# A change to a kernel

A Trainium2 kernel in Tile for eight cores. Each change is traced through the code before it is run; then its result is given, and at the end why.

## The inputs

From the reference program:

~~~python
D_MODEL = 1024
BATCH = 1
SEQ = 1024
DEPTH = 1
N_META = 16
CHUNK = 64
PAD_FRONT = CHUNK - N_META
N_BRANCH = 3
BRANCH_WIDTH = D_MODEL
NORM_EPS = 1e-6
DT_MIN = 0.001
DT_MAX = 0.1
SSD_HEAD_DIM = 64
SSD_HEADS = BRANCH_WIDTH // SSD_HEAD_DIM
SSD_WIDTH = SSD_HEADS * SSD_HEAD_DIM
SSD_GROUPS = 2
SSD_STATE = 128
SSD_CONV = 4
SSD_XBC = SSD_WIDTH + 2 * SSD_GROUPS * SSD_STATE
SC_WIDTH = BRANCH_WIDTH
SC_CONV = 3
DN_HEAD_DIM = 128
DN_HEADS = BRANCH_WIDTH // DN_HEAD_DIM
DN_WIDTH = DN_HEADS * DN_HEAD_DIM
DN_CONV = 4
IN_SIZES = (
    SSD_WIDTH,
    SSD_XBC,
    SSD_HEADS,
    SC_WIDTH,
    SC_WIDTH,
    SC_WIDTH,
    SC_WIDTH,
    3 * DN_WIDTH,
    DN_WIDTH,
    DN_HEADS,
    DN_HEADS,
    N_BRANCH * D_MODEL,
)
IN_WIDTH = sum(IN_SIZES)
kernel_name = "hybrid_ssd_shortconv_gdn_block"
_first_inputs = setup_float32
_narrow_inputs = setup_float32
~~~

The reference program's inputs, by name, type and shape, before any split over the cores:

~~~text
x: bfloat16 [1, 1024, 1024]
meta_tokens: bfloat16 [16, 1024]
norm_pre: bfloat16 [1, 1024]
norm_post: bfloat16 [1, 1024]
w_in: bfloat16 [1, 1024, 13856]
ssd_conv_w: bfloat16 [1, 4, 1536]
ssd_conv_b: bfloat16 [1, 1536]
ssd_dt_bias: bfloat16 [1, 16]
ssd_a_log: bfloat16 [1, 16]
ssd_d: bfloat16 [1, 16]
ssd_norm: bfloat16 [1, 1024]
sc_conv_w: bfloat16 [1, 3, 1024]
dn_conv_w: bfloat16 [1, 4, 3072]
dn_dt_bias: bfloat16 [1, 8]
dn_a_log: bfloat16 [1, 8]
dn_norm: bfloat16 [1, 128]
w_branch: bfloat16 [1, 3, 1024, 1024]
w_out: bfloat16 [1, 1024, 1024]
~~~

## The kernel

This version passes the check below. Parts that the changes do not touch are left out, as marked.

~~~python
import ml_dtypes
import numpy as np
from concourse import bass, mybir
F32 = mybir.dt.float32
BF = mybir.dt.bfloat16
ACT = mybir.ActivationFunctionType
OP = mybir.AluOpType
GROUPS = [list(range(8))]
C = 104
NC_ = 5
PT = C * NC_
OWN = PT // 8
OH = OWN + 3
HB = 4 * OWN
D = 1024
EPS = 1e-6
NCH = 2 * NC_
LEVELS = [1, 2, 4, 8, 16, 32, 64]
OFF = dict(z=0, x=1024, B=2048, C=2304, dt=2560, scb=2576, scc=3600, sch=4624, scg=5648,
           q=6672, k=7696, v=8720, dnz=9744, b=10768, a=10776, gate=10784)
def input_shard_spec():
    return {}
# ... lines 23 to 26 left out
    lev = []
    for b in LEVELS:
        same = (s // (2 * b)) == (l // (2 * b))
        lev.append((same & ((s // b) % 2 == 1) & ((l // b) % 2 == 0)) | (s == l))
    lev = np.stack(lev, axis=1).astype(np.float32)
# ... lines 32 to 37 left out
def kernel(tc, ins, outs):
# ... lines 39 to 53 left out
    with tc.sbuf_pool(name="big", bufs=1) as big, tc.sbuf_pool(name="cst", bufs=1) as cst, \
            tc.sbuf_pool(name="wk", bufs=2) as wk, \
            tc.psum_pool(name="psA", bufs=1) as psA, tc.psum_pool(name="psG", bufs=4) as psG:
        def ctile(shape, dt, name):
            return cst.tile(shape, dt, name=name)
        def pg(shape, dt=F32):
            return psG.tile(shape, dt, name="g", tag="g")
        XG, WB0, WB1, WB2, WO, SM = 16384, 33024, 49408, 65792, 82176, 98560
        def btile(shape, dt, name, off):
            return big.tile(shape, dt, name=name, offset=off)
# ... lines 64 to 85 left out
        slots = {nm: 2048 * i for i, nm in enumerate(("k", "q", "v", "x", "scc", "sch", "dnz", "z"))}
        slots.update({nm: 2048 * i for i, nm in enumerate(("scb", "scg", "g0", "g1"))})
        def load_w(nm, col, after=None):
            wt[nm] = wg2 if nm == "g2" else btile([128, 8, 128], BF, f"w_{nm}", slots[nm])
            if after is not None:
                nc.vector.tensor_copy(wt[nm][:, 0, 0:1], after)
            nc.sync.dma_start(out=wt[nm][:], in_=w_in[0, :, bass.ds(col, 128)].rearrange("(k p) c -> p k c", p=128))
# ... lines 93 to 100 left out
        CW = ("q", "k", "v", "x", "s")
# ... lines 102 to 131 left out
        post = {"k": kq[:, 0, :], "q": kq[:, 1, :]}
        for nm in ("v", "x", "B", "C"):
            post[nm] = ctile([128, 2 * PT], BF, f"p_{nm}")[:]
        rsm = ctile([OWN, 8, 2, 4], F32, "rsm")
        def pview(nm, p):
            return post[nm][:, p * PT:(p + 1) * PT].rearrange("p (r t) -> p r t", r=8)
# ... lines 138 to 142 left out
        def gather(p):
            cc.remote_dma_broadcast_einops(xg[p][:].rearrange("p r k t -> p r (k t)"),
                                           xs[p][:].rearrange("p k t -> p (k t)"),
                                           remote_sem=cc.sems[p], repeat="R p c -> S p R c")
            cc.wait_inc(cc.sems[p], 16, acquire=[xg[p][:]])
        for p in range(2):
            xn = btile([OH, D], BF, f"xn{p}", WO + 4096 + 2048 * p)
            ss = wk.tile([OH, 1], F32, name="ssx", tag="ssx")
            nc.scalar.activation(xn[:], xo[p][:], ACT.Square, accum_out=ss[:])
            nc.vector.tensor_scalar(ss[:], ss[:], 1.0 / D, EPS, OP.mult, OP.add)
            rs = wk.tile([OH, 1], F32, name="rsx", tag="rsx")
# ... lines 154 to 184 left out
        for hf in range(2):
# ... lines 186 to 194 left out
        for n in range(4):
            for k in range(5):
                if n < 2:
                    nc.scalar.activation(dgb[:, n, k, :], ident[:], ACT.Copy, scale=cwbf[:, n, k:k + 1])
        def own_bc(p):
            ps = pg([128, 4, OH])
            for n in range(4):
                for k in range(8):
                    nc.tensor.matmul(ps[:, n, :], lhsT=wbc[:, k, 128 * n:128 * n + 128], rhs=xc[p][:, k, :],
                                     start=k == 0, stop=k == 7, skip_group_check=True)
            hb_ = btile([128, 4, OH], BF, f"bch{p}", WB2 + 15104)
            nc.scalar.activation(hb_[:], ps[:], ACT.Copy)
            def second():
                pc = pg([128, 4, OWN])
                for n in range(4):
                    for k in range(5):
                        nc.tensor.matmul(pc[:, n, :], lhsT=dgb[:, n, k, :], rhs=hb_[:, n, k:k + OWN] if k < 4 else ones[:, 0:OWN],
                                         start=k == 0, stop=k == 4, skip_group_check=True)
                th = btile([128, 4, OWN], BF, f"bct{p}", WB2 + 15648)
                nc.scalar.activation(th[:], pc[:], ACT.Tanh)
                inc = 0
                for i, nm in enumerate(("B", "C")):
                    snd = btile([128, 2, 4, OWN], BF, f"s{nm}{p}", WB2 + 8192 + 1056 * (2 * p + i))
                    for q in range(2):
                        nc.vector.scalar_tensor_tensor(snd[:, q], th[:, 2 * i + q, :].unsqueeze(1).to_broadcast([128, 4, OWN]),
                                                       1.0, pc[:, 2 * i + q, :].unsqueeze(1).to_broadcast([128, 4, OWN]),
                                                       OP.add, OP.mult)
                    inc += cc.remote_dma_broadcast_einops(pview(nm, p), snd[:].rearrange("p a b t -> p (a b t)"),
                                                          remote_sem=cc.sems[8 + p], rearrange="R p (S t) -> S p R t")
                cc.wait_inc(cc.sems[8 + p], inc, acquire=[pview(nm, p) for nm in ("B", "C")])
            return second
        taps = dict(q=4, k=4, v=4, x=5, s=3)
        cwf = ctile([128, 5, 8], F32, "cwf")
        dg = {}
        def diag(names):
            n0, n1 = 0, len(names)
            pcw = pg([128, 5, 8], BF)
            for n in range(n0, n1):
# ... lines 233 to 249 left out
        m2 = ctile([C, 2, C], BF, "m2")
        lev = ctile([C, len(LEVELS), C], BF, "lev")
        sel = ctile([96, 30], BF, "sel")
        tri = ctile([C, C], F32, "tri")
# ... lines 254 to 257 left out
        nc.sync.dma_start(out=m2[:], in_=t_m2[:, :, :])
        nc.sync.dma_start(out=lev[:], in_=t_lev[:, :, :])
        bias3 = ctile([128, 3], BF, "bias3")
        alog3 = ctile([128, 3], BF, "alog3")
        for t, sname, dname in ((bias3, "ssd_dt_bias", "dn_dt_bias"), (alog3, "ssd_a_log", "dn_a_log")):
            nc.sync.dma_start(out=t[:, 0:2], in_=ins[sname][0:1, bass.ds(pid * 2, 2)].to_broadcast([128, 2]))
            nc.sync.dma_start(out=t[:, 2:3], in_=ins[dname][0:1, bass.ds(pid, 1)].to_broadcast([128, 1]))
        dvec = ctile([128, 1], BF, "dvec")
        for h in range(2):
            nc.sync.dma_start(out=dvec[64 * h:64 * h + 64, :],
                              in_=ins["ssd_d"][0:1, bass.ds(pid * 2 + h, 1)].to_broadcast([64, 1]))
        nc.sync.dma_start(out=snw[:], in_=ins["ssd_norm"][0].rearrange("(r p) -> p r", p=128))
        nc.sync.dma_start(out=dnw[:], in_=ins["dn_norm"][0].rearrange("(p a) -> p a", a=1))
        for nm in ("dnz", "scc", "sch"):
            load_w(nm, pid * 128 + OFF[nm])
        wb = [None] * 3
        def load_big(nm, src, off):
            t = btile([128, 8, D], BF, nm, off)
            for hf in range(4):
                nc.gpsimd.tensor_copy(t[:, 2 * hf, 0:1], post["x"][:, 0:1])
                nc.sync.dma_start(out=t[:, 2 * hf:2 * hf + 2, :],
                                  in_=src[256 * hf:256 * hf + 256, :].rearrange("(k p) c -> p k c", p=128))
            return t
        def load_wb(n, off):
            wb[n] = load_big(f"wb{n}", ins["w_branch"][0, n], off)
        turn = [0]
        def pair(shape=(128, HB)):
            turn[0] ^= 1
            return [psA.tile(list(shape), F32, name="pa", tag=f"pa{turn[0]}{h}") for h in range(2)]
        def proj(nm, p):
            ps = pair()
            w = wt[nm]
            for k in range(8):
                for h in range(2):
                    nc.tensor.matmul(ps[h][:], lhsT=w[:, k, :], rhs=xg[p][:, 4 * h:4 * h + 4, k, :],
                                     start=k == 0, stop=k == 7)
            return ps
        hist = {}
        halo = {}
        def evac(nm, ps, fill_):
            hl = 2 if nm == "s" else 3
            t = wk.tile([128, 3 + PT], BF, name="hist", tag="hist", bufs=3)
            if nm not in halo:
                halo[nm] = ctile([128, 3], BF, f"halo_{nm}")
                nc.vector.memset(t[:, 0:hl], 0.0)
                last = True
            else:
                nc.vector.tensor_copy(t[:, 0:hl], halo[nm][:, 0:hl])
                last = False
            for h in range(2):
                fill_(t[:, hl + h * HB:hl + h * HB + HB], ps[h], h)
            if last:
                nc.vector.tensor_copy(halo[nm][:, 0:hl], t[:, PT:PT + hl])
            return t
        def conv(nm, t):
            hl = 2 if nm == "s" else 3
            ps = pair()
            kk = taps[nm]
            for k in range(kk):
                for h in range(2):
                    nc.tensor.matmul(ps[h][:], lhsT=dg[nm][:, k, :], rhs=t[:, h * HB + k:h * HB + k + HB] if k <= hl else ones[:],
                                     start=k == 0, stop=k == kk - 1)
            return ps
        def silu(o, ps, scale):
            th = wk.tile([128, HB], BF, name="th", tag="th", bufs=3)
            nc.scalar.activation(th[:], ps[:], ACT.Tanh, scale=scale)
            nc.vector.scalar_tensor_tensor(o, th[:], 1.0, ps[:], OP.add, OP.mult)
        def convproj(nm, p):
            ps = proj(nm, p)
            hs = evac(nm, ps, lambda o, q, h: nc.scalar.activation(o, q[:], ACT.Copy))
            def second():
                pc = conv(nm, hs)
                for h in range(2):
                    t0 = p * PT + h * HB
                    silu(post[nm][:, t0:t0 + HB], pc[h], 1.0)
            return second
        zz = {}
        def zproj(nm, p):
            ps = proj(nm, p)
            zz[nm] = wk.tile([128, PT], BF, name=f"zz_{nm}", tag=f"zz_{nm}", bufs=1)
            for h in range(2):
                silu(zz[nm][:, h * HB:h * HB + HB], ps[h], 0.5)
        yb = {nm: [ctile([128, PT], BF, f"y_{nm}{p}") for p in range(2)] for nm in ("ssd", "dn")}
        gs = [None, None]
        def newgs(p):
            gs[p] = wk.tile([128, 8, 4, OWN], BF, name="gs", tag="gs", bufs=1)
        def gates(n, p):
            ps = proj(f"g{n}", p)
            for h in range(2):
                nc.scalar.activation(gs[p][:, 4 * h:4 * h + 4, n, :], ps[h][:].rearrange("p (r t) -> p r t", t=OWN),
                                     ACT.Tanh, scale=0.5)
        def scproj(p):
            csb, bsb, hs = [], [], []
            def scc():
                ps = proj("scc", p)
                for h in range(2):
                    t = wk.tile([128, HB], BF, name="csb", tag="csb")
                    nc.scalar.activation(t[:], ps[h][:], ACT.Copy)
                    csb.append(t)
            def sch():
                ps = proj("sch", p)
                hs.append(evac("s", ps, lambda o, q, h: nc.vector.tensor_tensor(o, q[:], csb[h][:], OP.mult)))
            def scb():
                ps = proj("scb", p)
                for h in range(2):
                    t = wk.tile([128, HB], BF, name="bsb", tag="bsb")
                    nc.scalar.activation(t[:], ps[h][:], ACT.Copy)
                    bsb.append(t)
            def scs():
                pc = conv("s", hs[0])
                for h in range(2):
                    nc.vector.tensor_tensor(csb[h][:], pc[h][:], bsb[h][:], OP.mult)
            def scg():
                ps = proj("scg", p)
                for h in range(2):
                    silu(bsb[h][:], ps[h], 0.5)
                    nc.gpsimd.tensor_tensor(gs[p][:, 4 * h:4 * h + 4, 3, :],
                                            csb[h][:].rearrange("p (r t) -> p r t", t=OWN),
                                            bsb[h][:].rearrange("p (r t) -> p r t", t=OWN), OP.mult)
            return [scc, sch, scb, scs, scg]
        rkk = [ctile([C, NC_, 2], F32, f"rkk{p}") for p in range(2)]
        nrm = [ctile([C, NC_, 2], F32, f"nrm{p}") for p in range(2)]
        s2 = [ctile([C, NC_, 2], F32, f"s2{p}") for p in range(2)]
        br = [ctile([C, NC_], F32, f"br{p}") for p in range(2)]
        br2 = [ctile([C, NC_], F32, f"br2{p}") for p in range(2)]
        ek = [ctile([C, NC_], F32, f"ek{p}") for p in range(2)]
        ec = [ctile([C, NC_], F32, f"ec{p}") for p in range(2)]
        dt2 = [ctile([C, NC_, 2], F32, f"dt2{p}") for p in range(2)]
        def prep(p):
            tl = slice(p * PT, (p + 1) * PT)
            sq = btile([128, 2, PT], BF, f"sq{p}", SM + 4160)
            nc.vector.tensor_tensor(sq[:], kq[:, :, tl], kq[:, :, tl], OP.mult)
            ps = pg([C, NC_, 2])
            for c in range(NC_):
                t0 = c * C
                for i in range(2):
                    nc.tensor.matmul(ps[:, c, i:i + 1], lhsT=sq[:, i, t0:t0 + C], rhs=onesb[:, 0:1],
                                     start=True, stop=True, skip_group_check=True)
            nc.vector.tensor_scalar(s2[p][:], ps[:], EPS, None, OP.add)
            s2f = s2[p][:].rearrange("p c i -> p (c i)")
            nc.gpsimd.tensor_tensor(rkk[p][:].rearrange("p c i -> p (c i)"), s2f, mhalf[0:C, 0, 0:10], OP.pow)
            nc.vector.tensor_tensor(nrm[p][:], s2[p][:], rkk[p][:], OP.mult)
        def prep_b(p):
            cs = slice(p * NC_, (p + 1) * NC_)
            rk = rkk[p][:, :, 0]
            nc.gpsimd.tensor_tensor(br[p][:], beta[:, cs], rk, OP.mult)
            nc.gpsimd.tensor_tensor(br2[p][:], br[p][:], rk, OP.mult)
            nc.gpsimd.tensor_tensor(ek[p][:], erem[:, cs, 2], rk, OP.mult)
            nc.vector.tensor_scalar(ec[p][:], s2[p][:, :, 1], 512.0 * EPS, None, OP.mult)
            nc.gpsimd.tensor_copy(dt2[p][:], sp[:, cs, 0:2])
        S = {}
        st = {}
        def chunk_prep(p, c):
            g = p * NC_ + c
            t0 = g * C
            tl = slice(t0, t0 + C)
            d = st[g] = {}
            pt = pg([C, 4, 128], BF)
            for i, nm in enumerate(("k", "v", "x", "B")):
                tr = nc.tensor.transpose(pt[:, i, :], post[nm][:, tl], ident[:])
                if i == 0:
                    mark[0] = tr
            R2 = wk.tile([C, 256], BF, name="R2", tag="R2", bufs=10)
            kd = wk.tile([C, 128], BF, name="kd", tag="kd", bufs=10)
            xc = wk.tile([C, 2, 64], BF, name="xc", tag="xc", bufs=3)
            xd = wk.tile([C, 2, 64], BF, name="xd", tag="xd", bufs=3)
            bt = wk.tile([C, 128], BF, name="bt", tag="bt", bufs=3)
            nc.vector.tensor_scalar(R2[:, 0:128], pt[:, 1, :], nrm[p][:, c, 0:1], None, OP.mult)
            nc.scalar.activation(R2[:, 128:256], pt[:, 0, :], ACT.Copy, scale=necg[:, g:g + 1])
            nc.scalar.activation(kd[:], pt[:, 0, :], ACT.Copy, scale=ek[p][:, c:c + 1])
            nc.vector.tensor_tensor(xc[:], pt[:, 2, :].rearrange("p (h e) -> p h e", h=2),
                                    dt2[p][:, c, :].unsqueeze(2).to_broadcast([C, 2, 64]), OP.mult)
            nc.scalar.activation(bt[:], pt[:, 3, :], ACT.Copy)
            nc.gpsimd.tensor_tensor(xd[:], xc[:], erem[:, g, 0:2].unsqueeze(2).to_broadcast([C, 2, 64]), OP.mult)
            pb = pg([128, 3, C])
            for i in range(3):
                nc.tensor.matmul(pb[:, i, :], lhsT=sel[:, 3 * g + i:3 * g + i + 1].to_broadcast([96, 128]), rhs=R96[:], start=i == 0, stop=False,
                                 skip_group_check=True)
            ea = wk.tile([128, 3, C], BF, name="ea", tag="ea", bufs=2)
            nc.scalar.activation(ea[:], pb[:], ACT.Exp)
            nc.tensor.matmul(pb[0:C], lhsT=ident[0:C, 0:C], rhs=m2[:, 1, :].unsqueeze(1).to_broadcast([C, 3, C]),
                             start=False, stop=True, skip_group_check=True)
            dec = wk.tile([C, 3, C], BF, name="dec", tag="dec", bufs=2)
            for i in range(3):
                nc.scalar.activation(dec[:, i, :], pb[0:C, i, :], ACT.Exp, bias=ncum[:, g, i:i + 1])
            qe = wk.tile([128, C], BF, name="qe", tag="qe", bufs=10)
            nc.gpsimd.tensor_tensor(qe[:], post["q"][:, tl], ea[:, 2, :], OP.mult)
            ce = wk.tile([128, 2, C], BF, name="ce", tag="ce", bufs=3)
            nc.gpsimd.tensor_tensor(ce[:], post["C"][:, tl].unsqueeze(1).to_broadcast([128, 2, C]), ea[:, 0:2, :], OP.mult)
            dm = wk.tile([C, C], BF, name="dm", tag="dm", bufs=2)
            nc.gpsimd.tensor_tensor(dm[:], dec[:, 2, :], m2[:, 0, :], OP.mult)
            pk = pg([C, 3, C])
            nc.tensor.matmul(pk[:, 0:2, :], lhsT=post["k"][:, tl], rhs=kq[:, :, tl], start=True, stop=True)
            nc.tensor.matmul(pk[:, 2, :], lhsT=post["B"][:, tl], rhs=post["C"][:, tl], start=True, stop=True)
            LT = wk.tile([C, C], BF, name="LT", tag="LT", bufs=10)
            QK = wk.tile([C, C], BF, name="QK", tag="QK", bufs=10)
            nc.vector.scalar_tensor_tensor(LT[:], pk[:, 0, :], br2[p][:, c:c + 1], dm[:], OP.mult, OP.mult)
            nc.vector.scalar_tensor_tensor(QK[:], pk[:, 1, :], rkk[p][:, c, 0:1], dec[:, 2, :], OP.mult, OP.mult)
            ml = wk.tile([C, 2, C], BF, name="ml", tag="ml", bufs=3)
            nc.vector.tensor_tensor(ml[:], dec[:, 0:2, :], pk[:, 2, :].unsqueeze(1).to_broadcast([C, 2, C]), OP.mult)
            d.update(R2=R2, kd=kd, xc=xc, xd=xd, bt=bt, qe=qe, ce=ce, LT=LT, QK=QK, ml=ml)
        def inverse(batches):
            X = [None] * len(batches)
            XT = [None] * len(batches)
            idc = ident[0:C, 0:C]
            for i, b in enumerate(LEVELS):
                lastl = i == len(LEVELS) - 1
                T = []
                for q, gs_ in enumerate(batches):
                    n = len(gs_)
                    pT = pg([C, n, C])
                    mm = nc.tensor.matmul(pT[:], lhsT=idc, rhs=idc.unsqueeze(1).to_broadcast([C, n, C]), start=True,
                                          stop=False, skip_group_check=True)
                    if q == 0:
                        mark[0] = mm
                    for j, g in enumerate(gs_):
                        nc.tensor.matmul(pT[:, j, :], lhsT=st[g]["LT"][:], rhs=idc if X[q] is None else X[q][:, j, :],
                                         start=False, stop=True, skip_group_check=True)
                    t = wk.tile([C, n, C], BF, name="T", tag="T", bufs=3)
                    nc.vector.tensor_tensor(t[:], pT[:], lev[:, i, :].unsqueeze(1).to_broadcast([C, n, C]), OP.mult)
                    T.append(t)
                for q, gs_ in enumerate(batches):
                    n = len(gs_)
                    pXT = pg([C, n, C])
                    for j, g in enumerate(gs_):
                        nc.tensor.matmul(pXT[:, j, :], lhsT=T[q][:, j, :], rhs=idc if X[q] is None else XT[q][:, j, :],
                                         start=True, stop=True, skip_group_check=True)
                    Xn = T[q]
                    if X[q] is not None and not lastl:
                        pX = pg([C, n, C])
                        for j, g in enumerate(gs_):
                            nc.tensor.matmul(pX[:, j, :], lhsT=XT[q][:, j, :], rhs=T[q][:, j, :],
                                             start=True, stop=True, skip_group_check=True)
                        Xn = wk.tile([C, n, C], BF, name="X", tag="X", bufs=4)
                        nc.vector.tensor_copy(Xn[:], pX[:])
                    XTn = wk.tile([C, n, C], BF, name="XT", tag="XT", bufs=4)
                    nc.scalar.activation(XTn[:], pXT[:], ACT.Copy)
                    X[q], XT[q] = Xn, XTn
                yield
            for q, gs_ in enumerate(batches):
                for j, g in enumerate(gs_):
                    st[g]["XT"] = XT[q][:, j, :]
        def gdn_a(p, c):
            g = p * NC_ + c
            d = st[g]
            pu = pg([C, 256])
            mark[0] = nc.tensor.matmul(pu[:], lhsT=d["XT"], rhs=d["R2"][:], start=True, stop=True)
            uw = d["R2"]
            nc.vector.tensor_scalar(uw[:], pu[:], br[p][:, c:c + 1], None, OP.mult)
            pgp = pg([128, 256])
            nc.tensor.matmul(pgp[:, 0:128], lhsT=uw[:, 128:256], rhs=d["kd"][:], start=True, stop=True)
            nc.tensor.matmul(pgp[:, 128:128 + C], lhsT=uw[:, 128:256], rhs=d["QK"][:], start=True, stop=True)
            GT = wk.tile([128, 128], BF, name="GT", tag="GT", bufs=5)
            nc.scalar.activation(GT[:], pgp[:, 0:128], ACT.Copy)
            PTt = wk.tile([128, C], BF, name="PTt", tag="PTt", bufs=5)
            nc.vector.tensor_tensor(PTt[:], pgp[:, 128:128 + C], d["qe"][:], OP.add)
            d.update(GT=GT, PTt=PTt)
        def gdn_b(p, c):
            g = p * NC_ + c
            d = st[g]
            uw = d["R2"]
            first = "b" not in S
            ps = pg([128, 128])
            mark[0] = nc.tensor.matmul(ps[:], lhsT=d["kd"][:], rhs=uw[:, 0:128], start=True, stop=first)
            Sb_old = S.get("b")
            if not first:
                nc.tensor.matmul(ps[:], lhsT=d["GT"][:], rhs=Sb_old[:], start=False, stop=True)
            po = pg([C, 128])
            nc.tensor.matmul(po[:], lhsT=d["QK"][:], rhs=uw[:, 0:128], start=True, stop=first)
            if not first:
                nc.tensor.matmul(po[:], lhsT=d["PTt"][:], rhs=Sb_old[:], start=False, stop=True)
            Sb = wk.tile([128, 128], BF, name="Sb", tag="Sb", bufs=3)
            Sf = wk.tile([128, 128], F32, name="Sf", tag="Sf", bufs=3)
            if first:
                nc.vector.tensor_copy(Sb[:], ps[:])
                nc.vector.tensor_copy(Sf[:], ps[:])
            else:
                nc.vector.scalar_tensor_tensor(Sb[:], S["f"][:], etot[:, g, 2:3], ps[:], OP.mult, OP.add)
                nc.vector.scalar_tensor_tensor(Sf[:], S["f"][:], etot[:, g, 2:3], ps[:], OP.mult, OP.add)
            S["b"], S["f"] = Sb, Sf
            on = wk.tile([C, 128], BF, name="on", tag="on")
            ss = wk.tile([C, 1], F32, name="sso", tag="sso", bufs=4)
            nc.scalar.activation(on[:], po[:], ACT.Square, accum_out=ss[:])
            nc.gpsimd.tensor_scalar(ss[:], ss[:], 4.0 / 128, ec[p][:, c:c + 1], OP.mult, OP.add)
            f = wk.tile([C, 1], F32, name="fo", tag="fo", bufs=4)
            nc.gpsimd.tensor_tensor(f[:], ss[:], mhalf[0:C, 0, 0:1], OP.pow)
            nc.scalar.activation(on[:], po[:], ACT.Copy, scale=f[:])
            d["on"] = on
        def gdn_c(p, c):
            d = st[p * NC_ + c]
            pt = pg([128, C], BF)
            nc.tensor.transpose(pt[:], d["on"][:], ident[0:C, 0:C])
            nc.vector.scalar_tensor_tensor(yb["dn"][p][:, c * C:c * C + C], pt[:], dnh[:],
                                           zz["dnz"][:, c * C:c * C + C], OP.mult, OP.mult)
        def chunk_ssd(p, c):
            g = p * NC_ + c
            t0 = g * C
            d = st[g]
            py = pg([128, C])
            first = "hb" not in S
            for h in range(2):
                hs = slice(64 * h, 64 * h + 64)
                nc.tensor.matmul(py[hs, :], lhsT=d["xc"][:, h, :], rhs=d["ml"][:, h, :], start=True, stop=first,
                                 skip_group_check=True)
                if not first:
                    nc.tensor.matmul(py[hs, :], lhsT=S["hb"][:, hs], rhs=d["ce"][:, h, :], start=False, stop=True,
                                     skip_group_check=True)
            if g < NCH - 1:
                ps = pg([128, 128])
                nc.tensor.matmul(ps[:], lhsT=d["bt"][:], rhs=d["xd"][:].rearrange("p h e -> p (h e)"),
                                 start=True, stop=True)
                hf = wk.tile([128, 128], F32, name="hf", tag="hf", bufs=3)
                hb = wk.tile([128, 128], BF, name="hb", tag="hb", bufs=3)
                if first:
                    nc.vector.tensor_copy(hf[:], ps[:])
                else:
                    for h in range(2):
                        hs = slice(64 * h, 64 * h + 64)
                        nc.vector.scalar_tensor_tensor(hf[:, hs], S["hf"][:, hs], etot[:, g, h:h + 1], ps[:, hs],
                                                       OP.mult, OP.add)
                nc.gpsimd.tensor_copy(hb[:], hf[:])
                S["hb"], S["hf"] = hb, hf
            yv = wk.tile([128, C], BF, name="yv", tag="yv")
            nc.vector.scalar_tensor_tensor(yv[:], post["x"][:, t0:t0 + C], dvf[:], py[:], OP.mult, OP.add)
            nc.vector.tensor_tensor(yb["ssd"][p][:, c * C:c * C + C], yv[:], zz["z"][:, c * C:c * C + C], OP.mult)
        def a2a(nm, p):
            src = gs[p][:].rearrange("p s n t -> p (s n t)") if nm == "gs" else yb[nm][p][:]
            n = 4 if nm == "gs" else 1
            o, sem = r_in[nm, p], cc.sems[2 + lanes.index((nm, p))]
            inc = cc.remote_dma_broadcast_einops(o[:], src, remote_sem=sem, rearrange="R p (S t) -> S p R t")
            cc.wait_inc(sem, inc, acquire=[o[:]])
            return o[:].rearrange("p r (n t) -> p r n t", n=n)
        def ssd_norm(r4):
            r = r4[:, :, 0, :]
            q = wk.tile([128, 8, OWN], BF, name="sqs", tag="sqs", bufs=1)
            nc.scalar.activation(q[:], r, ACT.Square)
            ps = pg([OWN, 2])
# ... lines 595 to 597 left out
            v = wk.tile([OWN, 2], F32, name="rsv", tag="rsv", bufs=1)
            nc.vector.tensor_scalar(v[:], ps[:], 1.0 / 512, 4.0 * EPS, OP.mult, OP.add)
            rs = wk.tile([OWN, 2], F32, name="rss", tag="rss", bufs=1)
            nc.gpsimd.tensor_tensor(rs[:], v[:], mhalf[0:OWN, 0, 0:2], OP.pow)
            o = wk.tile([128, 8, OWN], BF, name="yns", tag="yns", bufs=1)
            nc.vector.tensor_tensor(o[:], r, snw[:].unsqueeze(2).to_broadcast([128, 8, OWN]), OP.mult)
            rd = wk.tile([OWN, 2, OWN], F32, name="rd", tag="rd", bufs=1)
            for gI in range(2):
# ... lines 606 to 608 left out
            for gI in range(2):
                js = slice(4 * gI, 4 * gI + 4)
                nc.vector.tensor_tensor(o[:, js, :], o[:, js, :],
                                        pr[:, gI, :].unsqueeze(1).to_broadcast([128, 4, OWN]), OP.mult)
            return o[:]
        def branch(n, p, y, gr, acc):
            if n == 2:
                o = btile([128, 8, OWN], BF, f"mg{p}", SM + 6208)
            else:
                o = acc if acc is not None else btile([128, 8, OWN], F32, f"acc{p}", SM + 4096)
            pss = pair((128, 4, OWN))
            for mh in range(2):
# ... lines 621 to 629 left out
                else:
                    tmp = wk.tile([128, 4, OWN], F32, name="btmp", tag="btmp", bufs=1)
                    nc.vector.scalar_tensor_tensor(tmp[:], gr[:, ms, n, :], 1.0, ps[:], OP.add, OP.mult)
                    nc.vector.tensor_tensor(o[:, ms, :], tmp[:], acc[:, ms, :], OP.add)
            return o
        xr = [kq[:].rearrange("p a t -> p (a t)")[0:OWN, D * p:D * p + D] for p in range(2)]
        def load_rows():
            nc.sync.dma_start(out=xr[0][0:16], in_=x_d[bass.ds(((pid + 7) % 8) * OWN + OWN - 16, 16), :])
            nc.sync.dma_start(out=xr[0][16:OWN], in_=x_d[bass.ds(pid * OWN, OWN - 16), :])
            nc.sync.dma_start(out=xr[1][:], in_=x_d[bass.ds(pid * OWN + PT - 16, OWN), :])
        def final(p, merged, nq):
            res = btile([OWN, D], BF, f"res{p}", (SM, WB1)[p])
            ssf = wk.tile([OWN, 2], F32, name="ssf", tag="ssf")
            pos = pair((OWN, 512))
            for mh in range(2):
                for hf in range(2):
                    for m in range(4 * mh, 4 * mh + 4):
                        nc.tensor.matmul(pos[hf][:], lhsT=merged[:, m, :], rhs=wo[0][:, m, 512 * hf:512 * hf + 512],
                                         start=m == 0, stop=m == 7)
            for hf in range(2):
                junk = btile([OWN, 512], BF, f"junk{p}{hf}", SM + 2048 + 1024 * hf)
                nc.scalar.activation(junk[:], pos[hf][:], ACT.Square, scale=float(D) ** -0.5, accum_out=ssf[:, hf:hf + 1])
            s1 = wk.tile([OWN, 1], F32, name="s1", tag="s1")
            nc.vector.tensor_scalar(s1[:], ssf[:, 0:1], ssf[:, 1:2], 4.0 * EPS, OP.add, OP.add)
            rs = wk.tile([OWN, 1], F32, name="rsf", tag="rsf")
            nc.gpsimd.tensor_tensor(rs[:], s1[:], mhalf[0:OWN, 0, 0:1], OP.pow)
            w = D // nq
            for q in range(nq):
                cs = slice(w * q, w * q + w)
                c0 = (w * q) % 512
                tmp = btile([OWN, w], BF, f"rtmp{p}{q}", SM + 2048 + 2 * w * q)
                nc.vector.scalar_tensor_tensor(tmp[:], pos[w * q // 512][:, c0:c0 + w], rs[:], npost[0:OWN, cs],
                                               OP.mult, OP.mult)
                nc.vector.tensor_tensor(res[:, cs], tmp[:], xr[p][:, cs], OP.add)
            return res
# ... lines 665 to 681 left out
            def __init__(self):
                self.items, self.pending = [], None
            def step(self, n=1):
                for _ in range(n):
                    nxt = self.items.pop(0)() if self.items else None
                    if self.pending is not None:
                        self.pending()
                    self.pending = nxt
            def flush(self):
                while self.items or self.pending is not None:
                    self.step()
        fill = Filler()
        def cp(nm, p):
            return lambda: convproj(nm, p)
        def zp(nm, p):
            return lambda: zproj(nm, p)
        raw = ctile([C, NCH, 4], F32, "raw")
        pst = pg([C, NCH, 4])
        def small(p):
            smr = btile([4, 2, HB], F32, f"smr{p}", SM + 2080 * p)
            pss = pair((4, 4, OWN))
            for h in range(2):
                for r in range(4):
                    nc.tensor.transpose(pss[h][:, r, :], rsm[:, 4 * h + r, p, :], identf[0:OWN, 0:OWN])
                nc.scalar.activation(smr[:, h, :], pss[h][:].rearrange("p r t -> p (r t)"), ACT.Copy)
            sm = smr[:].rearrange("p h t -> p (h t)")
            def second():
                for c in range(NC_):
                    nc.tensor.transpose(pst[:, p * NC_ + c, :], sm[:, c * C:c * C + C], identf[0:4, 0:4])
            return second
        t1 = ctile([C, NCH, 3], F32, "t1")
        ab = ctile([C, NCH, 3], F32, "ab")
        nea = ctile([128, 3], F32, "nea")
        sp = ctile([C, NCH, 3], F32, "sp")
        da = ctile([C, NCH, 3], F32, "da")
        cum = ctile([C, NCH, 3], F32, "cum")
        tot = ctile([128, NCH, 3], F32, "tot")
        ncum = ctile([C, NCH, 3], F32, "ncum")
        etot = ctile([128, NCH, 3], F32, "etot")
        erem = ctile([C, NCH, 3], F32, "erem")
        necg = ctile([C, NCH], F32, "necg")
        beta = ctile([C, NCH], F32, "beta")
        r1 = ctile([30, C], F32, "r1")
        r2 = ctile([30, C], F32, "r2")
# ... lines 726 to 729 left out
        def chain_a():
            nc.vector.tensor_copy(raw[:], pst[:])
            nc.vector.tensor_tensor(t1[:], raw[:, :, 0:3], bias3[0:C, :].unsqueeze(1).to_broadcast([C, NCH, 3]), OP.add)
            nc.vector.scalar_tensor_tensor(ab[:], t1[:], -1.0, t1[:], OP.mult, OP.max)
            nc.scalar.activation(beta[:], raw[:, :, 3], ACT.Tanh, scale=0.5)
# ... lines 735 to 739 left out
            nc.vector.scalar_tensor_tensor(sp[:], t1[:], 0.0, ab[:], OP.max, OP.add)
            nc.vector.scalar_tensor_tensor(da[:], sp[:], -1.0, nea[0:C, :].unsqueeze(1).to_broadcast([C, NCH, 3]),
                                           OP.mult, OP.mult)
        def chain_b():
            psc = pg([128, 2, 32])
            nc.tensor.matmul(psc[0:C, 0, 0:30], lhsT=tri[:], rhs=daf, start=True, stop=True)
            nc.tensor.matmul(psc[:, 1, 0:30], lhsT=onesf[:], rhs=daf, start=True, stop=True)
            nc.vector.tensor_copy(cumf, psc[0:C, 0, 0:30])
            nc.vector.tensor_copy(totf, psc[:, 1, 0:30])
            nc.vector.tensor_scalar(ncum[:], cum[:], -1.0, None, OP.mult)
            nc.scalar.activation(etot[:], tot[:], ACT.Exp)
            nc.vector.tensor_tensor(erem[:], tot[0:C], cum[:], OP.subtract)
            nc.scalar.activation(erem[:], erem[:], ACT.Exp)
            nc.scalar.activation(necg[:], cum[:, :, 2], ACT.Exp)
            nc.vector.tensor_scalar(necg[:], necg[:], -1.0, None, OP.mult)
        def chain_c():
            psr = pg([32, C])
            nc.tensor.transpose(psr[0:30, :], cumf, identf[0:C, 0:C])
            nc.vector.tensor_copy(R96[0:30, :], psr[0:30, :])
            nc.vector.tensor_tensor(r1[:], psr[0:30, :], R96[0:30, :], OP.subtract)
            nc.vector.tensor_copy(R96[32:62, :], r1[:])
            nc.vector.tensor_copy(lo[:], r1[:])
            nc.vector.tensor_tensor(r2[:], r1[:], lo[:], OP.subtract)
            nc.vector.tensor_copy(R96[64:94, :], r2[:])
        def vecs():
            nc.vector.scalar_tensor_tensor(dnh[:], post["x"][:, 0:1], 0.0, dnw[:], OP.mult, OP.add)
            nc.vector.scalar_tensor_tensor(dvf[:], post["x"][:, 0:1], 0.0, dvec[:], OP.mult, OP.add)
        dnh = ctile([128, 1], F32, "dnh")
        dvf = ctile([128, 1], F32, "dvf")
        fill.items += [cp("k", 0), cp("q", 0), cp("v", 0), lambda: small(0), lambda: small(1), lambda: prep(0), cp("x", 0),
                       lambda: chain_a(), lambda: own_bc(0), zp("z", 0), lambda: chain_b(), zp("dnz", 0), lambda: chain_c(), lambda: vecs(), lambda: own_bc(1)]
        fill.step(15)
        mark = [None]
        def recurrence():
            inv = [inverse([[p * NC_ + c for c in (0, 1, 2)], [p * NC_ + c for c in (3, 4)]]) for p in range(2)]
            for c in range(NC_):
                chunk_prep(0, c)
                chunk_ssd(0, c)
                yield
            rec["ssd", 0] = a2a("ssd", 0)
            for i in range(len(LEVELS)):
                next(inv[0])
                if i < NC_:
                    chunk_prep(1, i)
                if 1 <= i <= NC_:
                    chunk_ssd(1, i - 1)
                yield
            next(inv[0], None)
            rec["ssd", 1] = a2a("ssd", 1)
            load_rows()
            for i in range(len(LEVELS)):
                if i == 1:
                    gdn_a(0, 3)
                    gdn_a(0, 4)
                next(inv[1])
                if i == 0:
                    for c in range(3):
                        gdn_a(0, c)
                if i >= 2:
                    gdn_b(0, i - 2)
                if i >= 3:
                    gdn_c(0, i - 3)
                yield
            next(inv[1], None)
            gdn_c(0, NC_ - 1)
            rec["dn", 0] = a2a("dn", 0)
            gdn_a(1, 0)
            for c in range(NC_):
                if c < NC_ - 1:
                    gdn_a(1, c + 1)
                gdn_b(1, c)
                if c > 0:
                    gdn_c(1, c - 1)
                yield
            gdn_c(1, NC_ - 1)
            rec["dn", 1] = a2a("dn", 1)
        def reload(names):
            for nm in names:
                load_w(nm, pid * 128 + (OFF["gate"] + int(nm[1]) * D if nm[0] == "g" else OFF[nm]))
        def run(gen, plan):
            for n in plan:
                with tc.high_priority(offset=300):
                    more = next(gen, None)
                fill.step(n)
            with tc.high_priority(offset=300):
                next(gen, None)
        rec = {}
        prep_b(0)
        gt = [[lambda n=n, p=p: gates(n, p) for n in range(3)] for p in range(2)]
        def misc():
            prep_b(1)
            reload(("scb", "scg", "g0", "g1", "g2"))
            newgs(0)
        sc0, sc1 = scproj(0), scproj(1)
        def seq(*fs):
            def go():
                for f in fs:
                    r = f()
                return r
            return go
        npost = ctile([128, D], BF, "npost")
        nc.gpsimd.tensor_copy(npost[:, 0:1], post["x"][:, 0:1])
        nc.sync.dma_start(out=npost[:], in_=ins["norm_post"][0:1, :].to_broadcast([128, D]))
        load_wb(1, WB1)
        load_wb(0, WB0)
        wo = []
        def load_rest():
            load_wb(2, WB2)
            wo.append(load_big("wo", ins["w_out"][0], WO))
        def send_gs(p):
            rec["gs", p] = a2a("gs", p)
        mg = [None, None]
        ysn = [None, None]
        def norm_ssd(p):
            ysn[p] = ssd_norm(rec["ssd", p])
        def mix(n, p):
            gr = rec["gs", p]
            y = ysn[p] if n == 0 else gr[:, :, 3, :] if n == 1 else rec["dn", p][:, :, 0, :]
            mg[p] = branch(n, p, y, gr, mg[p])
        def last_gs(p):
            send_gs(p)
            if p == 0:
                newgs(1)
        res = [None, None]
        def fin(p, nq):
            res[p] = final(p, mg[p], nq)
        fill.items += [cp("k", 1), cp("q", 1), cp("v", 1), lambda: prep(1), cp("x", 1), misc, zp("z", 1)]
        fill.items += [seq(load_rest, sc0[0])] + sc0[1:] + gt[0][:2]
        fill.items += [gt[0][2], seq(lambda: last_gs(0), sc1[0])] + sc1[1:] + [lambda: norm_ssd(0)]
        fill.items += [zp("dnz", 1)] + gt[1] + [seq(lambda: send_gs(1), lambda: mix(1, 0))]
        fill.items += [lambda: mix(0, 0), lambda: mix(2, 0), lambda: norm_ssd(1), lambda: fin(0, 2), lambda: mix(1, 1), lambda: mix(0, 1)]
        run(recurrence(), [2, 1, 1, 1, 2] + [1] * 7 + [1] * 7 + [1] * 5)
        fill.flush()
        blk.__exit__(None, None, None)
        og = [[btile([OWN, 8, 1024], BF, "og0", 0)],
              [btile([OWN, 8, 256], BF, f"og1{q}", 16384 + 4096 * q) for q in range(4)]]
        with tc.collective(replica_groups=GROUPS, shared_outs=[t[:] for o in og for t in o], sems=5) as co:
            send_out(co, 0, 0, res[0], og[0])
            mix(2, 1)
            fin(1, 4)
            send_out(co, 1, 1, res[1], og[1])
~~~

## The check

Each version is built for the chip and then run in the instruction-level simulator with its race detector on. The run must end, and the outputs must be finite and agree with the reference within bounds. A version can fail by a data race, a semaphore race, a deadlock, NaN or inf, wrong values, a read of memory that it has not written, or a refusal by the build. The simulator fills memory that was never written with NaN and refuses most reads of bytes that still belong to an earlier tile. Tile gives a tile its slot at its first write; tiles of one tag take their slots in the order in which the code first writes them, while other ready work may be reordered; a deadlock over slots is found when the kernel is built. The race detector takes semaphore waits and drains, with what follows from them, as order. Queue order serves between TensorE's matmuls and transposes, except in the row-tile case below; on another engine it does not order a compute instruction's write after an earlier compute instruction's read, whatever the distance. It also counts as data races, when nothing orders them, two engines on one PSUM bank and 32-partition quadrant, reads included; two matmuls from different row tiles of one tiling mode into one bank and quadrant; and two Pool instructions in which different Q7 cores both read or both write the same 16 partitions, the cores being counted from each operand's start partition. A wait on an engine's compute instruction covers its earlier compute instructions. Most reads of SBUF or PSUM bytes last written under another tensor's name are refused, padding included.

## Change 1, to the kernel above

~~~diff
--- before.py
+++ after.py
@@ -274,7 +274,7 @@
         def load_big(nm, src, off):
             t = btile([128, 8, D], BF, nm, off)
             for hf in range(4):
-                nc.gpsimd.tensor_copy(t[:, 2 * hf, 0:1], post["x"][:, 0:1])
+                nc.gpsimd.tensor_copy(t[0:C, 2 * hf, 0:1], (st[0]["XT"][0:C, 0:1] if nm == "wb2" else post["x"][0:C, 0:1]))
                 nc.sync.dma_start(out=t[:, 2 * hf:2 * hf + 2, :],
                                   in_=src[256 * hf:256 * hf + 256, :].rearrange("(k p) c -> p k c", p=128))
             return t
@@ -334,7 +334,7 @@
         zz = {}
         def zproj(nm, p):
             ps = proj(nm, p)
-            zz[nm] = wk.tile([128, PT], BF, name=f"zz_{nm}", tag=f"zz_{nm}", bufs=1)
+            zz[nm] = wk.tile([128, PT], BF, name=f"zz_{nm}", tag=f"zz_{nm}", bufs=2)
             for h in range(2):
                 silu(zz[nm][:, h * HB:h * HB + HB], ps[h], 0.5)
         yb = {nm: [ctile([128, PT], BF, f"y_{nm}{p}") for p in range(2)] for nm in ("ssd", "dn")}
@@ -456,6 +456,12 @@
             ml = wk.tile([C, 2, C], BF, name="ml", tag="ml", bufs=3)
             nc.vector.tensor_tensor(ml[:], dec[:, 0:2, :], pk[:, 2, :].unsqueeze(1).to_broadcast([C, 2, C]), OP.mult)
             d.update(R2=R2, kd=kd, xc=xc, xd=xd, bt=bt, qe=qe, ce=ce, LT=LT, QK=QK, ml=ml)
+        ring = {"T": [0, 4, 0], "X": [0, 6, 3328], "XT": [0, 6, 8320]}
+        def itile(nm, n):
+            r = ring[nm]
+            t = btile([C, 4, C], BF, nm, WB2 + r[2] + 832 * (r[0] % r[1]))
+            r[0] += 1
+            return t[:, 0:n, :]
         def inverse(batches):
             X = [None] * len(batches)
             XT = [None] * len(batches)
@@ -473,8 +479,8 @@
                     for j, g in enumerate(gs_):
                         nc.tensor.matmul(pT[:, j, :], lhsT=st[g]["LT"][:], rhs=idc if X[q] is None else X[q][:, j, :],
                                          start=False, stop=True, skip_group_check=True)
-                    t = wk.tile([C, n, C], BF, name="T", tag="T", bufs=3)
-                    nc.vector.tensor_tensor(t[:], pT[:], lev[:, i, :].unsqueeze(1).to_broadcast([C, n, C]), OP.mult)
+                    t = itile("T", n)
+                    nc.vector.tensor_tensor(t, pT[:], lev[:, i, :].unsqueeze(1).to_broadcast([C, n, C]), OP.mult)
                     T.append(t)
                 for q, gs_ in enumerate(batches):
                     n = len(gs_)
@@ -488,10 +494,10 @@
                         for j, g in enumerate(gs_):
                             nc.tensor.matmul(pX[:, j, :], lhsT=XT[q][:, j, :], rhs=T[q][:, j, :],
                                              start=True, stop=True, skip_group_check=True)
-                        Xn = wk.tile([C, n, C], BF, name="X", tag="X", bufs=4)
-                        nc.vector.tensor_copy(Xn[:], pX[:])
-                    XTn = wk.tile([C, n, C], BF, name="XT", tag="XT", bufs=4)
-                    nc.scalar.activation(XTn[:], pXT[:], ACT.Copy)
+                        Xn = itile("X", n)
+                        nc.vector.tensor_copy(Xn, pX[:])
+                    XTn = itile("XT", n)
+                    nc.scalar.activation(XTn, pXT[:], ACT.Copy)
                     X[q], XT[q] = Xn, XTn
                 yield
             for q, gs_ in enumerate(batches):
@@ -771,45 +777,31 @@
         fill.step(15)
         mark = [None]
         def recurrence():
-            inv = [inverse([[p * NC_ + c for c in (0, 1, 2)], [p * NC_ + c for c in (3, 4)]]) for p in range(2)]
-            for c in range(NC_):
-                chunk_prep(0, c)
-                chunk_ssd(0, c)
+            inv = inverse([[0, 1, 2, 3], [4, 5, 6, 7], [8, 9]])
+            for p in range(2):
+                for c in range(NC_):
+                    chunk_prep(p, c)
+                    if c > 0:
+                        chunk_ssd(p, c - 1)
+                    yield
+                chunk_ssd(p, NC_ - 1)
+                rec["ssd", p] = a2a("ssd", p)
+            load_rows()
+            for _ in inv:
                 yield
-            rec["ssd", 0] = a2a("ssd", 0)
-            for i in range(len(LEVELS)):
-                next(inv[0])
-                if i < NC_:
-                    chunk_prep(1, i)
-                if 1 <= i <= NC_:
-                    chunk_ssd(1, i - 1)
-                yield
-            next(inv[0], None)
-            rec["ssd", 1] = a2a("ssd", 1)
-            load_rows()
-            for i in range(len(LEVELS)):
-                if i == 1:
-                    gdn_a(0, 3)
-                    gdn_a(0, 4)
-                next(inv[1])
-                if i == 0:
-                    for c in range(3):
-                        gdn_a(0, c)
-                if i >= 2:
-                    gdn_b(0, i - 2)
-                if i >= 3:
-                    gdn_c(0, i - 3)
-                yield
-            next(inv[1], None)
-            gdn_c(0, NC_ - 1)
-            rec["dn", 0] = a2a("dn", 0)
-            gdn_a(1, 0)
-            for c in range(NC_):
-                if c < NC_ - 1:
-                    gdn_a(1, c + 1)
-                gdn_b(1, c)
-                if c > 0:
-                    gdn_c(1, c - 1)
+            gdn_a(0, 0)
+            gdn_a(0, 1)
+            for g in range(NCH):
+                p, c = divmod(g, NC_)
+                if g < NCH - 2:
+                    gdn_a((g + 2) // NC_, (g + 2) % NC_)
+                if g == 0:
+                    load_wb(2, WB2)
+                gdn_b(p, c)
+                if g > 0:
+                    gdn_c((g - 1) // NC_, (g - 1) % NC_)
+                if g == NC_:
+                    rec["dn", 0] = a2a("dn", 0)
                 yield
             gdn_c(1, NC_ - 1)
             rec["dn", 1] = a2a("dn", 1)
@@ -844,7 +836,6 @@
         load_wb(0, WB0)
         wo = []
         def load_rest():
-            load_wb(2, WB2)
             wo.append(load_big("wo", ins["w_out"][0], WO))
         def send_gs(p):
             rec["gs", p] = a2a("gs", p)
@@ -864,11 +855,11 @@
         def fin(p, nq):
             res[p] = final(p, mg[p], nq)
         fill.items += [cp("k", 1), cp("q", 1), cp("v", 1), lambda: prep(1), cp("x", 1), misc, zp("z", 1)]
-        fill.items += [seq(load_rest, sc0[0])] + sc0[1:] + gt[0][:2]
-        fill.items += [gt[0][2], seq(lambda: last_gs(0), sc1[0])] + sc1[1:] + [lambda: norm_ssd(0)]
-        fill.items += [zp("dnz", 1)] + gt[1] + [seq(lambda: send_gs(1), lambda: mix(1, 0))]
+        fill.items += [seq(load_rest, sc0[0])] + sc0[1:]
+        fill.items += gt[0] + [seq(lambda: last_gs(0), sc1[0])]
+        fill.items += [zp("dnz", 1)] + sc1[1:] + [lambda: norm_ssd(0)] + gt[1] + [seq(lambda: send_gs(1), lambda: mix(1, 0))]
         fill.items += [lambda: mix(0, 0), lambda: mix(2, 0), lambda: norm_ssd(1), lambda: fin(0, 2), lambda: mix(1, 1), lambda: mix(0, 1)]
-        run(recurrence(), [2, 1, 1, 1, 2] + [1] * 7 + [1] * 7 + [1] * 5)
+        run(recurrence(), [2, 1, 1, 1, 2] + [1] * 5 + [1, 0, 1, 0, 1, 0, 1] + [1] * 10)
         fill.flush()
         blk.__exit__(None, None, None)
         og = [[btile([OWN, 8, 1024], BF, "og0", 0)],
~~~

### Trace

1. The hunks, in order:
   - `load_big`: the seed copy covers `t[0:C, ...]` and reads `st[0]["XT"]` for "wb2".
   - `zz` tags go from 1 buffer to 2.
   - `itile`: rings of 832-byte `big` tiles at WB2. T has 4 slots at +0, X has 6 at +3328, XT has 6 at +8320.
   - `inverse`: T, X and XT come from those rings.
   - `recurrence`: one inverse over ten chunks in three batches, with `gdn_a` two chunks ahead. `load_wb(2, WB2)` is called at g == 0.
   - `load_rest` loses `load_wb(2, WB2)`.
   - The fill list and the plan are reordered.

2. Ring sizes. A slot holds 4 x 104 x 2 = 832 bytes. T ends at 3328, X at 3328 + 4992 = 8320 and XT at 8320 + 4992 = 13312. All lie below 16384, and `bch` starts at 15104. The earlier `snd` tiles occupy 8192 to 12416 under XT. They are written in `own_bc`, whose text precedes the inverse, so their accessors are all older. No cycle arises there.

3. Does a T slot get reused while a later reader remains? At level 0, T0 to T2 take slots 0 to 2 and also serve as X. At level 1, q=0 takes slot 3. Then q=1 takes slot 0, whose last reader is the `pT` matmul of q=0, issued just before. Next, q=2 takes slot 1, last read by `pT` of q=1. At level 2, q=0 takes slot 2, last read by `pT` of level 1. The order closes this.

4. X and XT use three slots per level from six, so a slot returns after two levels. Old X is read only in the next level's `pT`, and old XT only in the next level's `pXT` and `pX`. At the last level XT counts 18, 19 and 20 land in slots 0, 1 and 2, that is WB2+8320 to WB2+10816. `st[0]["XT"]` is the slice j=0 of the tile in slot 0.

5. Other tags. All ten chunks are prepared before the inverse: R2, kd, qe, LT and QK have 10 buffers, which is enough. GT and PTt have 5, and `gdn_a` runs at most three ahead. For space, `wk` drops eleven 624-byte tiles (6864 bytes) and gains 2 x 1040 = 2080, so it shrinks.

6. The seed copy for wb2. `load_wb(2, WB2)` calls `load_big("wb2", ...)`, which makes `t = btile([128, 8, D], BF, nm, off)` over WB2 to WB2+16384. Its first write is `nc.gpsimd.tensor_copy(t[0:C, 2 * hf, 0:1], (st[0]["XT"][0:C, 0:1] if nm == "wb2" ...`. Both operands are SBUF, so Pool may run it. The source is the XT tile at WB2+8320, and the destination tile covers those bytes.

7. Can that copy ever start? wb2 receives its place at its first write, which is this copy with hf=0. The place contains the XT tile of batch 0, so that tile must be released first. A release depends on all accessors of a tile, and the copy itself reads that XT tile, as do the copies for hf=1, 2 and 3. So the copy needs a release that needs the copy. Nothing else breaks the cycle: `st[0]["XT"]` is a slice of the ring tile, not a copy elsewhere. Reordering other ready work does not help.

8. Do the later readers of XT matter as well? At g == 0 only `gdn_a` for 0, 1 and 2 has been issued. `gdn_a` for 3 to 9 still reads `d["XT"]` from all three last-level tiles. They do not depend on wb2, so a scheduler could let them run first while wb2 waits. By themselves they need not block; were placement ignored, they would instead read overwritten bytes. The self-dependence of step 7 does not need them.

9. Fill order against the plan, for `zz["z"]`. The first five trips consume 2+1+1+1+2 = 7 items, and the seventh is `zp("z", 1)`. `step` calls the item at once, and `zproj` rebinds `zz["z"]`. `chunk_ssd(0, 4)` runs after the fifth yield, in trip 6, and multiplies by `zz["z"]`, now the tile of half 1. Two buffers keep the old tile alive, but the dictionary no longer names it. Chunk 4 of half 0 gets a wrong gate.

10. The same question for `zz["dnz"]`. The items run 7, then sc0 to 12, gt[0] to 15 and `last_gs` to 16; item 17 is `zp("dnz", 1)`. The plan reaches 12 after ten trips and 16 after seventeen, so trip 18 (g=0) runs item 17. `gdn_c(0, 0)` follows in trip 19 and reads the half 1 tile, as do chunks 1 to 4. These are finite wrong values, found only in a run.

11. Remaining order. Items number 32 and the plan runs 26, with 27 trips for 27 yields. `rec["dn", 0]` is set at g == 5 and `mix(2, 0)` is item 28, in the flush. `wb[2]` is filled at trip 18, before it. `newgs(1)` follows the send of gs 0, so the single gs buffer has no later reader of its old tile. The body of `branch` is partly left out and is not needed here.

12. Weighing. The gates of steps 9 and 10 would give wrong values in any completed run. The cycle of step 7 is met earlier, since slot deadlocks are found while the kernel is built, and it holds on every schedule. The forecast is a deadlock: wb2 waits for an XT tile that its own first write must still read. If placement by explicit offset were not held back by releases, wrong values or a read of another tile's bytes would follow instead.

Verdict before the run: it deadlocks (chance of passing: 3 in 100).

### Result

The version deadlocked.

~~~text
concourse.bass_interp.DeadlockException: Deadlock detected!
Tile wb2_2235 (needed by I-2236, InstTensorCopy from kernel.py::277) is waiting for a slot of tag 'offset=65792 bytes=16384 bufs=1 align_bytes=32' of pool 'big' (bufs=1); live tiles on the bytes of that tag's free slots: XT_2166.
If tiles on the same bytes must be live at the same time, give one of them other bytes, for example with offset= or a larger ring window.
Core 0, ins I-2237, InstDMACopy from kernel.py::278 deadlocked waiting for instruction I-2236, InstTensorCopy from kernel.py::277 to complete in instruction I-2237
Core 0, ins I-2239, InstDMACopy from kernel.py::278 deadlocked waiting for instruction I-2238, InstTensorCopy from kernel.py::277 to complete in instruction I-2239
Core 0, ins I-2851, InstMatmult from kernel.py::631 deadlocked waiting for instruction I-2237, InstDMACopy from kernel.py::278 to complete in instruction I-2851
Core 0, ins I-2851, InstMatmult from kernel.py::631 deadlocked waiting for instruction I-2236, InstTensorCopy from kernel.py::277 to complete in instruction I-2851
Core 0, ins I-2852, InstMatmult from kernel.py::631 deadlocked waiting for instruction I-2237, InstDMACopy from kernel.py::278 to complete in instruction I-2852
Core 0, ins I-2852, InstMatmult from kernel.py::631 deadlocked waiting for instruction I-2851, InstMatmult from kernel.py::631 to start in instruction I-2852
Core 0, ins I-2853, InstMatmult from kernel.py::631 deadlocked waiting for instruction I-
~~~

## Trying a fix

Step 7 found it: I-2236 is wb2's seed copy, and XT_2166 is its own source under wb2_2235 at 65792. The seed needs a source outside WB2. Steps 9 and 10 hold too: `zz` needs the half in its key, for both gates.

~~~diff
--- before.py
+++ after.py
@@ -275,5 +275,5 @@
             t = btile([128, 8, D], BF, nm, off)
             for hf in range(4):
-                nc.gpsimd.tensor_copy(t[0:C, 2 * hf, 0:1], (st[0]["XT"][0:C, 0:1] if nm == "wb2" else post["x"][0:C, 0:1]))
+                nc.gpsimd.tensor_copy(t[:, 2 * hf, 0:1], post["x"][:, 0:1])
                 nc.sync.dma_start(out=t[:, 2 * hf:2 * hf + 2, :],
                                   in_=src[256 * hf:256 * hf + 256, :].rearrange("(k p) c -> p k c", p=128))
@@ -335,7 +335,7 @@
         def zproj(nm, p):
             ps = proj(nm, p)
-            zz[nm] = wk.tile([128, PT], BF, name=f"zz_{nm}", tag=f"zz_{nm}", bufs=2)
+            zz[nm, p] = wk.tile([128, PT], BF, name=f"zz_{nm}", tag=f"zz_{nm}", bufs=2)
             for h in range(2):
-                silu(zz[nm][:, h * HB:h * HB + HB], ps[h], 0.5)
+                silu(zz[nm, p][:, h * HB:h * HB + HB], ps[h], 0.5)
         yb = {nm: [ctile([128, PT], BF, f"y_{nm}{p}") for p in range(2)] for nm in ("ssd", "dn")}
         gs = [None, None]
@@ -555,5 +555,5 @@
             nc.tensor.transpose(pt[:], d["on"][:], ident[0:C, 0:C])
             nc.vector.scalar_tensor_tensor(yb["dn"][p][:, c * C:c * C + C], pt[:], dnh[:],
-                                           zz["dnz"][:, c * C:c * C + C], OP.mult, OP.mult)
+                                           zz["dnz", p][:, c * C:c * C + C], OP.mult, OP.mult)
         def chunk_ssd(p, c):
             g = p * NC_ + c
@@ -586,5 +586,5 @@
             yv = wk.tile([128, C], BF, name="yv", tag="yv")
             nc.vector.scalar_tensor_tensor(yv[:], post["x"][:, t0:t0 + C], dvf[:], py[:], OP.mult, OP.add)
-            nc.vector.tensor_tensor(yb["ssd"][p][:, c * C:c * C + C], yv[:], zz["z"][:, c * C:c * C + C], OP.mult)
+            nc.vector.tensor_tensor(yb["ssd"][p][:, c * C:c * C + C], yv[:], zz["z", p][:, c * C:c * C + C], OP.mult)
         def a2a(nm, p):
             src = gs[p][:].rearrange("p s n t -> p (s n t)") if nm == "gs" else yb[nm][p][:]
~~~

With `post["x"]` as source, wb2 waits for the ring tiles' last uses. The last are the `gdn_a` matmuls up to chunk 9, and none of them needs wb2, which is first read by `mix(2, 0)` in the flush. Each `zz` tag has two tiles in all and two buffers, so no space is added. The remaining risk is a reader of `zz` in a left-out line, or a race that the deadlock hid; both look small. Chance of passing: 88 in 100.

The patched version passed the check.

The pass confirms that a seed source outside WB2 removes the cycle, and that load_wb(2, WB2) at g == 0 may stay ahead of the later gdn_a calls. The zz keys were not tested alone, and the patched version was not run on a chip. The patch cures the fault. It keeps the rings and the single inverse, and gives up only the explicit tie of the seed to the inverse. `st[0]["R2"]` in wk would be another source (not run).

## Why change 1 failed

A tile takes its place at its first write, once every earlier tile on its bytes is released, and a release depends on all accessors. So the instruction that makes the first write must not read a tile on those bytes. The rule comes from the language's release scheme and the build's message. Before the change the seed read `post["x"]`, outside WB2, and XT lived in `wk`.

The build stops while the instructions are being ordered, so no program exists and nothing reaches a chip.

The trace in hindsight. Steps 6 and 7 decided it, and they hold. Step 2 is slightly off in placing all of 8192 to 12416 under XT, since 8192 to 8320 belongs to the last X slot, which does not touch the outcome. Step 4 is loose too: X takes no ring slot at the first and the last level, where the T tile serves in its place or X is not needed; its slots still return only after two levels. The pass bears out step 8: the `gdn_a` calls that follow `load_wb(2, WB2)` in the text still read XT, and wb2 waits for them without a cycle. Steps 9 and 10 named a second fault, the gates of half 1 bound before half 0's last reader of `z` and all its readers of `dnz` were issued. The failing version never ran far enough to show it, and the patched version does not have it, so no run tested it alone. Step 11 noted the left-out part of `branch` without resting on it.

To carry over. When a tile is given an explicit offset over bytes of other tiles, check that the instruction making its first write does not read one of those tiles, and that no other use of them depends on that write, since either holds back the very release it waits for.
